# A change to a kernel

A Trainium2 kernel in raw Bass for eight cores. Each change is traced through the code before it is run; then its result is given, and at the end why.

## The inputs

From the reference program:

~~~python
D_MODEL = 1024
BATCH = 8
SEQ = 2048
DEPTH = 1
DEC_BATCH = 128
DEC_SEQ = 4
PAST_LEN = 16384
PAGE_SIZE = 128
N_META = 16
POOL_WINDOWS = (2, 4, 8, 16)
N_POOL_GROUPS = len(POOL_WINDOWS)
POOL_W = D_MODEL // 2
POOL_GC = POOL_W // N_POOL_GROUPS
POOL_BUF = max(POOL_WINDOWS) - 1
CONV_W = D_MODEL - POOL_W
CONV_HEADS = 4
CONV_K = 3
CONV_BUF = CONV_K - 1
MIX_W = POOL_W + CONV_W
IN_W = POOL_W + 3 * CONV_W
D_FF = 4 * D_MODEL
EPS = 1e-6
kernel_name = "hymba_pool_shortconv_decode_step"
def setup_inputs(seed: int = 0) -> dict:
    key = jax.random.key(seed)
    ks = jax.random.split(key, 16)
    f32 = jnp.float32
    n = lambda k, s, sc: jax.random.normal(k, s, f32) * sc
    return {
        "x_prompt": n(ks[0], (BATCH, SEQ, D_MODEL), 1.0),
        "x_sample": n(ks[1], (DEC_BATCH, DEC_SEQ, D_MODEL), 1.0),
        "state_pool": n(ks[2], (DEPTH, DEC_BATCH, POOL_BUF, POOL_W), 1.0),
        "state_conv": n(ks[3], (DEPTH, DEC_BATCH, CONV_BUF, CONV_W), 1.0),
        "meta_tokens": n(ks[4], (N_META, D_MODEL), 1.0),
        "norm1_g": 1.0 + n(ks[5], (DEPTH, D_MODEL), 0.05),
        "w_in": n(ks[6], (DEPTH, D_MODEL, IN_W), D_MODEL ** -0.5),
        "pool_w": n(ks[7], (DEPTH, N_POOL_GROUPS, POOL_GC, POOL_GC), POOL_GC ** -0.5),
        "pool_scale": 1.0 + n(ks[8], (DEPTH, POOL_W), 0.1),
        "conv_w": n(ks[9], (DEPTH, CONV_K, CONV_W), CONV_K ** -0.5),
        "w_out": n(ks[10], (DEPTH, MIX_W, D_MODEL), MIX_W ** -0.5),
        "norm2_g": 1.0 + n(ks[11], (DEPTH, D_MODEL), 0.05),
        "w1": n(ks[12], (DEPTH, D_MODEL, D_FF), D_MODEL ** -0.5),
        "w2": n(ks[13], (DEPTH, D_FF, D_MODEL), D_FF ** -0.5),
        "final_g": 1.0 + n(ks[14], (D_MODEL,), 0.05),
    }
~~~

## The kernel

This version passes the check below. Parts that the changes do not touch are left out, as marked.

~~~python
import contextlib
import numpy as np
import concourse.bass as bass
import concourse.mybir as mybir
from concourse.bass_utils import run_bass_kernel_spmd
F32 = mybir.dt.float32
BF16 = mybir.dt.bfloat16
U8 = mybir.dt.uint8
ALU = mybir.AluOpType
AF = mybir.ActivationFunctionType
N_CORES = 8
D = 1024
# ... lines 13 to 20 left out
NG = len(PROMPT_COLS)
LAST = NG - 1
SKIP = tuple(NMETA if g == 0 else 0 for g in range(NG))
CSKIP = tuple(NMETA - 2 if g == 0 else 0 for g in range(NG))
SCOLS = tuple(NS if g == LAST else 0 for g in range(NG))
M_OUT = tuple(PROMPT_COLS[g] + SCOLS[g] for g in range(NG))
N_IN = tuple(SKIP[g] + M_OUT[g] for g in range(NG))
NB = max(N_IN)
H = 16
# ... lines 30 to 32 left out
TM = M_OUT[LAST] // 2
UP7 = tuple(range(2, 19))
DOWN7 = (1, 2, 3, 4, 6, 7, 8, 9, 11, 12, 13, 14, 16, 17)
# ... lines 36 to 41 left out
    def wait_ge(self, sem, count):
        if count > self.passed.get(id(sem), 0):
            self.queue.wait_ge(sem, count)
            self.passed[id(sem)] = count
def build_nc():
# ... lines 47 to 61 left out
    yg = [dout("y%d" % g, [4, 128, 2, M_OUT[g]] if g < LAST else [2, 2, 128, 4, TM]) for g in range(NG)]
# ... lines 63 to 98 left out
    WS = carve(4 * 4, F32)
# ... lines 100 to 114 left out
    carve(4 * M_OUT[LAST] * 4, F32)
    CV0 = carve(2 * NB * 4, F32, "p (t n) -> p t n", t=2, at=CV_OFF)
    CV1 = carve(2 * NB * 4, F32, "p (t n) -> p t n", t=2, at=UBS_OFF)
    CVL = carve(4 * M_OUT[LAST] * 4, F32, "p (t n) -> p t n", t=4, at=CV_OFF)
# ... lines 119 to 145 left out
    ASUM_OFF, XSUM_OFF, RT_OFF = CV_OFF, CV_OFF + 3 * HALF, CV_OFF + 6 * HALF
    RT = [carve(NB * 4, F32, at=RT_OFF + j * NB * 4) for j in range(4)]
# ... lines 148 to 156 left out
    TSQ = carve(2 * M_OUT[LAST] * 4, F32, "p (t n) -> p t n", t=2, at=RT_OFF)
# ... lines 158 to 164 left out
    def cvbuf(g, p):
        return CVL[:, 2 * p:2 * p + 2, :] if g == LAST else (CV0, CV1)[p]
# ... lines 167 to 174 left out
    def sums_at(off, g):
        h = M_OUT[g] // 2
        return [carve(4 * h * 2, BF16, "p (k n) -> p k n", k=4, at=off + j * 4 * h * 2) for j in range(4 if g == LAST else 3)]
    def xsums(i):
        t = sums_at(XSUM_OFF, i % NG)
        return {1: t[0], 2: t[1], 4: t[2], 3: t[3] if i % NG == LAST else xhalves(i % NG)[0][1]}
# ... lines 181 to 205 left out
    for i in range(NSTEP - 3):
        ROUND += [("D", i, u) for u in range(2)] if i in DOWN7 else [("d", i, p) for p in DORDER[i]]
# ... lines 208 to 212 left out
    for kind, g, p in ROUND:
        unit = (kind, g, p)
        if kind in "UD":
# ... lines 216 to 218 left out
            for first, q in BANKS[unit].items():
                BEFORE[unit + (first,)] = [held[q]] if q in held else []
                held[q] = unit + (first,)
# ... lines 222 to 233 left out
    def bank(kind, i, u, first):
        return psall[:, 512 * BANKS[kind, i, u][first]:512 * BANKS[kind, i, u][first] + M_OUT[i % NG]]
    def ups(i):
        return 2 * sum(j < i for j in UP7)
    def downs(i):
        return 2 * sum(j < i for j in DOWN7)
# ... lines 240 to 263 left out
    with contextlib.ExitStack() as st:
# ... lines 265 to 309 left out
        def lifted(n, q):
            return raised, 4 * (n - 1) + (11, 12, 22, 21).index(q) + 1
# ... lines 312 to 319 left out
        def emptied(kind, g, p, first=0):
            if kind == "U":
                n = ups(g) + p + 1
                return lifted(n, 21) if first == 1 else built(n, 12 if first == 5 else 11)
            if kind == "D":
                return added(downs(g) + p + 1, {1: 4, 5: 3, 2: 2}[first])
            if kind == "u":
                return (u_out_v, p + 1) if g == 0 else (u_taken, p + 1) if g == 1 else (u_out_a, 2 * (g - 2) + p + 1) if g < LAST else (us_out, p + 1)
            if kind == "c":
                return (c_out_v, 2 * g + p + 1) if g < 2 else (c_out_a, 2 * (g - 2) + p + 1) if g < LAST else (cs_out, p + 1)
# ... lines 330 to 348 left out
        def _(queue):
# ... lines 350 to 373 left out
            L = H + PROMPT_COLS[LAST]
# ... lines 375 to 390 left out
            for j in range(2):
                e.wait_ge(t_scaled, j + 1)
                queue.dma_start(out=yg[LAST][0, j], in_=OUT[0][:, 4 * j:4 * j + 4, :]).then_inc(y_out, 16)
            e.wait_ge(t_scaled, 3)
            queue.dma_start(out=yg[LAST][1, 0], in_=OUT[1][:, 0:4, :]).then_inc(y_out, 16)
# ... lines 396 to 401 left out
        def _(queue):
# ... lines 403 to 481 left out
            def mixed_chunk(g, k):
                if k == 0:
                    e.wait_ge(pool0_done, g + 1)
                    if g == LAST:
                        e.wait_ge(spool, 1)
                elif k < 4:
                    e.wait_ge(pool_done, 3 * g + k)
                    if g == LAST:
# ... lines 490 to 527 left out
            def product(kind, i, u, j, first, w, x, done):
                h, out = M_OUT[i % NG] // 2, bank(kind, i, u, first)
                for t in range(2):
                    for k in range(4):
                        ins = queue.matmul(out=out[:, t * h:(t + 1) * h], lhsT=rows(w, k)[:, t * 128:(t + 1) * 128], rhs=x[:, k, 0:h],
                                           start=(j == first and t + k == 0), stop=(t == 1 and k == 3), skip_group_check=True)
# ... lines 534 to 619 left out
            def tail_up(half, p):
                lo, h = half * TM, p // 2
                ps = claim("f", NSTEP - 1 + half, p)
                for t in range(2):
                    f = 2 * (p % 2) + t
                    for k in range(8):
                        ins = queue.matmul(out=ps[:, t, 0:TM], lhsT=W1H[1][h][:, k, f * 128:(f + 1) * 128], rhs=H2[LAST][:, k, lo:lo + TM],
# ... lines 627 to 719 left out
            for i in range(NSTEP - 3):
                if i in DOWN7:
# ... lines 722 to 816 left out
        def free_a2(e, i, p):
# ... lines 818 to 827 left out
            else:
                before = min(i, NSTEP - 1) - 2
                if before in DOWN7:
# ... lines 831 to 836 left out
        def _(queue):
# ... lines 838 to 909 left out
            def scan(g, c):
# ... lines 911 to 914 left out
                if g == 0:
                    e.wait_ge(scan0_done, c)
                    first = s[:, H - 1:H]
                else:
                    e.wait_ge(ws_kept, i - 2)
                    if g < LAST or c == 1:
                        e.wait_ge(ws_kept, i - 1)
                    e.wait_ge(pool_done, i - 1)
                    first = WS[:, c:c + 1]
                if g == LAST and c > 1:
                    e.wait_ge(spool, SPOOL[c])
                queue.tensor_tensor_scan(out=s[:, H:L], data0=u[:, H:L], data1=u[:, H - w:L - w], initial=first, op0=ALU.add, op1=ALU.subtract).then_inc(scan_done, 1)
# ... lines 927 to 933 left out
            def spool0():
# ... lines 935 to 937 left out
                queue.tensor_tensor(out=MD[0][:, 0, PROMPT_COLS[LAST]:M_OUT[LAST]], in0=UBS[:, 0, 224:288], in1=UBS[:, 0, 240:304], op=ALU.subtract).then_inc(spool, 1)
            def spool_end(c):
                levels = c + 1
                e.wait_ge(spool, SPOOL[c] + levels + 1)
                queue.tensor_tensor(out=MD[0][:, c, PROMPT_COLS[LAST]:M_OUT[LAST]], in0=PT[(levels - 1) % 2][:, 240:304], in1=PT[levels % 2][:, 240:304],
# ... lines 943 to 948 left out
            def conv_stap(c, j):
                n = PROMPT_COLS[LAST]
# ... lines 951 to 953 left out
            def y_out_pair(g, p):
                c0, n = 2 * p, M_OUT[g]
                e.wait_ge(b_full, 2 * g + p + 1)
                for c in (c0, c0 + 1):
                    e.wait_ge(tap[c], taps(g + 1))
                    if g == LAST:
# ... lines 960 to 986 left out
                e.wait_ge(spool, 16)
                e.wait_ge(pool_done, 15)
                e.wait_ge(y_done, 10)
                for done in (npp_out, nps_out, ncp_out, ncs_out):
                    e.wait_ge(done, 16)
            def weight_sum(dst, w, s1, s2, j):
                (a11, a12), (a21, a22) = w
                p, q, op = {1: (a21, a22, ALU.add), 2: (s1, a11, ALU.subtract), 4: (a12, s2, ALU.subtract), 3: (a11, a21, ALU.subtract)}[j]
                return queue.tensor_tensor(out=dst, in0=p, in1=q, op=op)
            def sum_w1(b, u, j):
                for h in range(2):
                    e.wait_ge(w1_in[b % 2][h], 16 * (b // 2 + 1))
                if b == 0:
                    region_free(e)
                if j == 3:
                    e.wait_ge(*w1_ready(b, u, 1))
                    if b == 0:
                        e.wait_ge(f_full, 8)
                    elif b == NBLK - 1:
                        e.wait_ge(up_last_full, ups(NG * b))
                else:
                    if b:
                        e.wait_ge(up_last_full, ups(NG * b - 1) + u + 1)
                    if j > 1:
                        e.wait_ge(*w1_ready(b, u, j // 2))
                weight_sum(w1s(b, u, j)[0], w1q(b, u), WS1[u][1], WS1[u][2], j).then_inc(w1_diff if j == 3 else w1_sum, 1)
            def sum_w2(b, u, j):
                e.wait_ge(w2_in[u], 16 * (b + 1))
                e.wait_ge(w2_in[2 + u], 16 * (b + 1))
                if j == 3:
                    e.wait_ge(*w2_ready(b, u, 1))
                    if b < NBLK - 1:
                        e.wait_ge(d_full, plain(NG * b) + DORDER[NG * b].index(2 + u) + 1)
                    else:
                        e.wait_ge(up_last_full, ups(NG * b))
                else:
                    if b:
                        e.wait_ge(down_last_full, downs(NG * b - 1) + u + 1)
                    else:
                        region_free(e)
                        for v in range(4):
                            e.wait_ge(*squared(1, v))
                    if j > 1:
                        e.wait_ge(*w2_ready(b, u, j // 2))
                pieces = w2s(b, u, j)
                if len(pieces) == 1:
                    weight_sum(pieces[0], w2q(u), WS2[u][1], WS2[u][2], j).then_inc(w2_diff if j == 3 else w2_sum, 1)
                else:
                    (a11, a12), (a21, a22) = w2q(u)
                    for k in range(2):
                        ins = queue.tensor_tensor(out=pieces[k], in0=a12[:, 2 * k:2 * k + 2, :], in1=WS2[u][2][:, 2 * k:2 * k + 2, :], op=ALU.subtract)
                    ins.then_inc(w2_sum, 1)
            def column_sum(x, t, j):
                (b11, b12), (b21, b22) = x
                p, q, op = {3: (b22, b12, ALU.subtract), 2: (t[3], b11, ALU.add), 1: (b22, t[2], ALU.subtract), 4: (b21, t[2], ALU.subtract)}[j]
                return queue.tensor_tensor(out=t[j], in0=p, in1=q, op=op)
            def sum_x(i, j):
                g = i % NG
                e.wait_ge(applied, 8 * (3 + g) + 8)
                if j != 3 or g == LAST:
                    e.wait_ge(stat_full, 10)
                    if ups(i):
                        e.wait_ge(up_last_full, ups(i))
                elif g < 2:
                    e.wait_ge(f_full, 4 * g + 4)
                if j == 2:
                    e.wait_ge(*x_ready(i, 3))
                elif j != 3:
                    e.wait_ge(*x_ready(i, 2))
                column_sum(xhalves(g), xsums(i), j).then_inc(x_diff if j == 3 else x_sum, 1)
            def sum_a(i, j):
                for p in range(4):
                    hidden(e, i, p)
                n = downs(i) // 2
                if j == 3:
                    e.wait_ge(y_done, 10)
                else:
                    e.wait_ge(stat_full, 10)
                    if n:
                        e.wait_ge(down_last_full, 2 * n)
# ... lines 1067 to 1073 stand in the diff
                t = kept(u, part)[:, 0:m]
                e.wait_ge(*upped(n + 1, j))
                e.wait_ge(*took(n + 1, part))
                queue.tensor_tensor(out=t, in0=bank("U", i, u, first), in1=t, op=ALU.add).then_inc(made, 1)
            def add_down(i, u, j):
                g, h, n = i % NG, M_OUT[i % NG] // 2, downs(i) + u
                first, k, c = {1: (1, 0, 0), 5: (5, 1, 1), 6: (1, 0, 1), 2: (2, 0, 0), 3: (5, 0, 1), 7: (1, 1, 1), 4: (1, 1, 0)}[j]
                x = xcols(g, 4 * k + 2 * u, 4 * k + 2 * u + 2)[:, :, c * h:(c + 1) * h]
                e.wait_ge(*downed(n + 1, j))
                if j in (2, 3, 7):
                    e.wait_ge(*added(n + 1, {2: 1, 3: 6, 7: 5}[j]))
                queue.tensor_tensor(out=x, in0=bank("D", i, u, first).rearrange("p (t n) -> p t n", t=2), in1=x, op=ALU.add).then_inc(down_last_added if j == 4 else down_added, 1)
            def square(i, p, m, lo, n):
                e.wait_ge(relu_done, relus(i) + p + 1)
                free_a2(e, i, p)
                r = rbuf(i, p)[:, :, 0:n]
                queue.tensor_tensor(out=A2[m][:, 2 * p:2 * p + 2, lo:lo + n], in0=r, in1=r, op=ALU.mult).then_inc(squared_v, 1)
            def tail_add(half, p):
                i = 4 * half + p
                x = X[LAST][:, 2 * p:2 * p + 2, half * TM:half * TM + TM]
                e.wait_ge(t_full, i + 1)
                queue.tensor_tensor(out=x, in0=tail_pair(p)[:, :, 0:TM], in1=x, op=ALU.add).then_inc(t_added, 1)
            def tail_scale(half, j):
                y = OUT[half][:, 4 * j:4 * j + 4, :]
                e.wait_ge(t_rs, half + 1)
                e.wait_ge(t_gain_a, 8 + 4 if half else 4 * j + 4)
                if half and j:
                    e.wait_ge(t_gain_p, 4)
                queue.tensor_tensor(out=y, in0=y, in1=PSP[2][:, half, 0:TM].unsqueeze(1).to_broadcast([128, 4, TM]), op=ALU.mult).then_inc(t_scaled, 1)
            queue.memset(ONES, 1.0 / D).then_inc(ones_set, 1)
            queue.memset(ONES32, 1.0 / D).then_inc(ones32_set, 1)
            queue.memset(ZERO, 0.0).then_inc(zero_set, 1)
            e.wait_ge(cst_in, 16)
            for c in range(4):
                queue.tensor_scalar(out=PSC[:, c:c + 1], in0=psc[:, c:c + 1], scalar1=1.0 / POOL_WIN[c], scalar2=None, op0=ALU.mult).then_inc(psc_set, 1)
            for j in range(4):
                gain(0, 2 * j)
                gain(0, 2 * j + 1)
                halves(0, j, j + 1)
            cast_win0(1)
            cast_win0(2)
            cast_win0(5)
            cast_win0(7)
            gain(1, 1)
            u_out(0)
            u_out(1)
            gain(1, 4)
            scan0(1)
            scan0(2)
            gain(1, 6)
            gain(1, 7)
            add_square(1, 6, 4)
            add_square(2, 7, 5)
            halves(1, 0, 7, 6)
            add_half(0, 7)
            add_half(1, 8)
            scan(0, 1)
            c_out(0, 0)
            pool(0, 1)
            scan(0, 2)
            scale_u(0)
            scale_u(1)
            scan0(3)
            pool(0, 2)
            scan(0, 3)
            c_out(0, 1)
            pool(0, 3)
            z_out(0, 0)
            z_out(0, 1)
            conv_tap(0, 0, 1)
            conv_tap(0, 0, 2)
            c_out(1, 0)
            conv_tap(0, 2, 1)
            conv_tap(0, 3, 1)
            conv_tap(0, 1, 1)
            conv_tap(0, 2, 2)
            conv_tap(0, 1, 2)
            conv_tap(0, 3, 2)
            conv_rms(e, queue, 0, 1)
            c_out(1, 1)
# ... lines 1154 to 1338 left out
            square(1, 1, 1, 0, M_OUT[1])
            for j in (1, 2, 4):
                sum_w1(0, 1, j)
            def down_first(i):
                add_down(i, 0, 1)
                add_down(i, 0, 5)
                b = i // NG
                add_down(i, 0, 6)
                if i in (1, 2, 7, 12):
                    sum_x(i + 2, 3)
                if i == 17:
                    apply(10, 4)
                else:
                    sum_x(i + 2, 2)
                add_down(i, 0, 2)
                add_down(i, 0, 3)
                if i % NG == 3:
                    sum_w1(b + 1, 0, 4)
                if i == 17:
                    apply(10, 5)
                add_down(i, 0, 7)
                add_down(i, 1, 1)
                add_down(i, 1, 5)
                add_down(i, 0, 4)
                add_down(i, 1, 6)
                if i == 17:
                    apply(10, 6)
                else:
                    sum_x(i + 2, 1)
                add_down(i, 1, 2)
                add_down(i, 1, 3)
                if i % NG == 3:
                    sum_w1(b + 1, 0, 3)
                add_down(i, 1, 7)
            for i in range(NSTEP - 3):
                b, last = i // NG, i % NG == LAST
                if i == 0:
                    sum_w1(0, 0, 3)
                    sum_w1(0, 1, 3)
                    add_mlp(0, 0)
                    for k in range(3):
                        apply(9, k)
                    sum_x(2, 3)
                    sum_x(2, 2)
                    add_mlp(0, 2)
                    for k in range(3, 6):
                        apply(9, k)
                    sum_x(2, 1)
                    add_mlp(0, 1)
                    apply(9, 6)
                    apply(9, 7)
                    sum_w2(0, 0, 1)
                    sum_x(2, 4)
                    add_mlp(0, 3)
                    sum_w2(0, 0, 2)
                    sum_w2(0, 0, 4)
                    sum_w2(0, 0, 3)
                elif i in DOWN8:
                    add_mlp(i, 0)
                    sum_x(i + 2, 2)
                    sum_x(i + 2, 1)
                    sum_w2(b, 0, 1)
                    add_mlp(i, 2)
                    sum_w2(b, 0, 2)
                    sum_w2(b, 0, 4)
                    sum_w2(b, 0, 3)
                    sum_x(i + 2, 4)
                    add_mlp(i, 1)
                    sum_w2(b, 1, 1)
                    sum_w2(b, 1, 2)
                    sum_w2(b, 1, 4)
                    add_mlp(i, 3)
                    sum_w2(b, 1, 3)
                else:
                    down_first(i)
                    if i % NG == 3:
                        sum_w1(b + 1, 1, 1)
                    sum_x(i + 2, 4)
                    add_down(i, 1, 4)
                if i + 1 in DOWN7:
# ... lines 1419 to 1427 stand in the diff
                    sum_w1(b + 1, 1, 2)
                    sum_w1(b + 1, 1, 4)
                    sum_w1(b + 1, 1, 3)
                if i == 0:
                    for j in (1, 2, 4, 3):
                        sum_w2(0, 1, j)
                if i + 1 in DOWN7:
                    sum_a(i + 1, 1)
                    sum_a(i + 1, 4)
                if i == 16:
                    for k in range(4):
                        apply(10, k)
                if i > 14:
                    fold_sum(e, queue, i - 5)
                if i % NG == 2 and b < NBLK - 1:
                    sum_w1(b + 1, 0, 1)
                make(i + 2, 1, 11)
                make(i + 2, 1, 12)
                if i > 14:
                    low_part(e, queue, i - 5)
                make(i + 2, 1, 22)
                if i % NG == 2 and b < NBLK - 1:
                    sum_w1(b + 1, 0, 2)
            down_first(17)
            apply(10, 7)
            add_down(17, 1, 4)
            add_mlp(18, 0)
            for k in range(3):
                apply(11, k)
            add_mlp(18, 1)
            apply(11, 3)
            apply(11, 4)
            fold_sum(e, queue, 12)
            apply(11, 5)
            low_part(e, queue, 12)
            add_mlp(18, 2)
            apply(11, 6)
            add_squares(e, queue, 13, 1)
            apply(11, 7)
            add_mlp(18, 3)
            apply(12, 0)
            apply(12, 1)
            add_squares(e, queue, 13, 2)
            square(19, 0, 1, 0, TM)
            add_squares(e, queue, 13, 3)
            for k in range(2, 5):
                apply(12, k)
            square(20, 0, 1, TM, TM)
            low_part(e, queue, 13)
            for k in range(5, 8):
                apply(12, k)
            for p in range(4):
                tail_add(0, p)
                apply(13, p)
            tail_add(1, 0)
            apply(13, 4)
            tail_add(1, 1)
            apply(13, 5)
            apply(13, 6)
            tail_add(1, 2)
            apply(13, 7)
            tail_add(1, 3)
            tail_scale(0, 0)
            tail_scale(0, 1)
            tail_scale(1, 0)
            tail_scale(1, 1)
        @block.scalar
        def _(queue):
            e = Engine(queue)
            def gain(g, k):
                e.wait_ge(cst_in, 16)
                e.wait_ge(x_in[g][k // 2], 16)
                queue.activation(out=H2[g][:, k:k + 1, :], in_=X[g][:, k:k + 1, :], func=AF.Copy, scale=g1T[:, k:k + 1]).then_inc(gained_a, 1)
            def square_piece(g, j):
                e.wait_ge(x_in[g][j], 16)
                if g:
                    e.wait_ge(stat_full, 1)
                queue.activation(out=SQ4[j][:, :, 0:N_IN[g]], in_=X[g][:, 2 * j:2 * j + 2, :], func=AF.Square).then_inc(first_sq, 1)
            def cast_win0(k):
                e.wait_ge(win0_in[k // 2], 16)
# ... lines 1508 to 1549 left out
                queue.copy(out=U1[:, 2 * p:2 * p + 2, H:H + N_IN[1]], in_=PSP[pair("u", 1, p)][:, :, 0:N_IN[1]]).then_inc(u_taken, 1)
            def u_halo_copy(g, p):
                c0, L = 2 * p, H + PROMPT_COLS[g]
                e.wait_ge(*(u_out_v, 2 * g + p + 1) if g < 2 else (u_out_a, 2 * (g - 2) + p + 1))
                if g:
                    r = 0 if g == 1 else g
                    e.wait_ge(pool_done, 3 * r + 2 * p + 1)
                    if p == 0:
                        e.wait_ge(pool0_done, r + 1)
                queue.copy(out=ubuf(g + 1)[:, c0:c0 + 2, 0:H], in_=ubuf(g)[:, c0:c0 + 2, L - H:L]).then_inc(u_halo, 1)
            def keep_ws(g, c):
                L, i = H + PROMPT_COLS[g], 3 * g + c - 1
                e.wait_ge(scan_done, i + 1)
                queue.copy(out=WS[:, c:c + 1], in_=PT[i % 2][:, L - 1:L]).then_inc(ws_kept, 1)
            def tap0(g, c):
                p, n = c // 2, PROMPT_COLS[g]
                e.wait_ge(z_done, 2 * g + p + 1)
                if g == 0:
                    e.wait_ge(stat_full, 2)
                else:
                    e.wait_ge(z_halo[c], g)
                    e.wait_ge(y_done, 7 if g == LAST else 2 * (g - 1) + p + 1)
                queue.activation(out=cvbuf(g, p)[:, c % 2, 0:n], in_=ZB[:, c, H - 2:H - 2 + n], func=AF.Copy, scale=cw[:, 0, c:c + 1]).then_inc(tap[c], 1)
            def stap0(c):
                n = PROMPT_COLS[LAST]
                e.wait_ge(z_done, 9 + c // 2)
                e.wait_ge(sc_in, 16)
                queue.activation(out=CVL[:, c, n:n + NS], in_=ZBS[:, c, 0:NS], func=AF.Copy, scale=cw[:, 0, c:c + 1]).then_inc(stap[c], 1)
            def z_halo_copy(g, c):
                L = H + PROMPT_COLS[g]
                e.wait_ge(tap[c], taps(g) + 3)
                queue.copy(out=ZB[:, c, H - 2:H], in_=ZB[:, c, L - 2:L]).then_inc(z_halo[c], 1)
            def u_out(g, p):
                c0, n = 2 * p, PROMPT_COLS[g]
                ps = PSP[pair("u", g, p)]
                e.wait_ge(u_full, 2 * g + p + 1)
                r = 0 if g == 2 else g - 1
                e.wait_ge(pool_done, 3 * r + 2 * p + 1)
                if p == 0:
                    e.wait_ge(pool0_done, r + 1)
                e.wait_ge(u_halo, 2 * (g - 1) + p + 1)
                queue.copy(out=UB[:, c0:c0 + 2, H:H + n], in_=ps[:, :, 0:n]).then_inc(u_out_a, 1)
                if SCOLS[g]:
                    e.wait_ge(y_done, 8)
                    queue.copy(out=UBS[:, c0:c0 + 2, 240:304], in_=ps[:, :, n:n + NS]).then_inc(us_out, 1)
            def c_out(g, p):
                c0, n = 2 * p, PROMPT_COLS[g]
                ps = PSP[pair("c", g, p)]
                e.wait_ge(c_full, 2 * g + p + 1)
                e.wait_ge(z_halo[c0], g)
                e.wait_ge(z_halo[c0 + 1], g)
                queue.copy(out=ZB[:, c0:c0 + 2, H:H + n], in_=ps[:, :, 0:n]).then_inc(c_out_a, 1)
                if SCOLS[g]:
                    queue.copy(out=ZBS[:, c0:c0 + 2, 32:96], in_=ps[:, :, n:n + NS]).then_inc(cs_out, 1)
            def scale_pool_w(q):
                e.wait_ge(pwf_in, 16)
                e.wait_ge(psc_set, 4)
                queue.activation(out=PWS[:, q, :], in_=PWF[:, q, :], func=AF.Copy, scale=PSC[:, q:q + 1]).then_inc(pws_set, 1)
            def fold_out(q):
                e.wait_ge(fold_full, q + 1)
                queue.copy(out=WOUT[:, q, :].rearrange("p (t n) -> p t n", t=2), in_=PSP[3]).then_inc(wout_folded, 1)
            def spool_less(c):
                levels = c + 1
                e.wait_ge(spool, SPOOL[c] + levels)
                queue.activation(out=PT[levels % 2][:, 240:304], in_=UBS[:, c, 240:304], func=AF.Copy, scale=-float(POOL_WIN[c])).then_inc(spool, 1)
            def relu(i, p, n):
                e.wait_ge(f_full, firsts(i) + p + 1)
                if i == 0:
                    e.wait_ge(o_full, 16)
                if p > 1 or i in (1, NSTEP):
                    e.wait_ge(*squared(i if p > 1 else i - 1, p - 2 if p > 1 else p + 2))
                if i == NSTEP - 1 and p == 0:
                    e.wait_ge(up_last_full, ups(15))
                queue.activation(out=rbuf(i, p)[:, :, 0:n], in_=PSP[pair("f", i, p)][:, :, 0:n], func=AF.Relu).then_inc(relu_done, 1)
            def square(i, p, m, lo, n):
                e.wait_ge(relu_done, relus(i) + p + 1)
                free_a2(e, i, p)
                queue.activation(out=A2[m][:, 2 * p:2 * p + 2, lo:lo + n], in_=rbuf(i, p)[:, :, 0:n], func=AF.Square).then_inc(squared_a, 1)
            def relu_square(i, p):
                n = M_OUT[i % NG]
# ... lines 1630 to 1636 stand in the diff
                if n == 0:
# ... lines 1638 to 1646 stand in the diff
                if q == 21:
                    e.wait_ge(up_last_full, n + 1)
                    y = bank("U", i, u, 1)
                else:
                    e.wait_ge(*built(n + 1, q))
                    y = kept(u, {11: 1, 12: 6, 22: 5}[q])[:, 0:m]
                queue.activation(out=y, in_=y, func=AF.Relu).then_inc(rectified, 1)
            def raise_(i, u, q):
                n, m = ups(i) + u, M_OUT[i % NG]
                h = m // 2
                y = bank("U", i, u, 1) if q == 21 else kept(u, {11: 1, 12: 6, 22: 5}[q])[:, 0:m]
                f, c = divmod(q - 11, 10)
                e.wait_ge(rectified, 4 * n + (11, 12, 22, 21).index(q) + 1)
                free_a2(e, i, 0)
# ... lines 1661 to 1666 stand in the diff
                if v:
                    sq(v, 3)
                rectify(i, 0, 11)
                raise_(i, 0, 11)
                rectify(i, 0, 12)
                take(i, 1, 1)
                raise_(i, 0, 12)
                take(i, 1, 5)
                rectify(i, 0, 22)
                raise_(i, 0, 22)
                take(i, 1, 6)
                if v:
                    high(v)
                rectify(i, 0, 21)
                raise_(i, 0, 21)
                for q in (11, 12, 22, 21):
                    rectify(i, 1, q)
                    raise_(i, 1, q)
            def tail_square(half, p):
                i = 4 * half + p
                e.wait_ge(t_added, i + 1)
                if half == 0 and p == 0:
                    e.wait_ge(raised, 4 * ups(19))
                if half == 0 and p in (1, 2):
                    e.wait_ge(sum_chain, chain(13) + 3)
                if p == 3:
                    e.wait_ge(t_sum, (1, 4)[half])
                queue.activation(out=tail_squares(half, p), in_=X[LAST][:, 2 * p:2 * p + 2, half * TM:half * TM + TM], func=AF.Square).then_inc(t_sq, 1)
            def tail_gain(half, k):
                e.wait_ge(t_added, 4 * half + k // 2 + 1)
                queue.activation(out=OUT[half][:, k:k + 1, :], in_=X[LAST][:, k:k + 1, half * TM:half * TM + TM], func=AF.Copy, scale=fgT[:, k:k + 1]).then_inc(t_gain_a, 1)
            def tail_log(half):
                e.wait_ge(stat_full, 15 + half)
                e.wait_ge(*(t_rs, 1) if half else (rs_done, 16))
                queue.activation(out=RS[:, 0:TM], in_=PSP[2][:, half, 0:TM], func=AF.Ln, bias=EPS).then_inc(t_ln, 1)
            def tail_rms(half):
                e.wait_ge(t_ln, half + 1)
                queue.activation(out=PSP[2][:, half, 0:TM], in_=RS[:, 0:TM], func=AF.Exp, scale=-0.5).then_inc(t_rs, 1)
            queue.dma_start(out=CST, in_=cst_d).then_inc(cst_in, 16)
            e.wait_ge(ones32_set, 1)
            queue.activation(out=RS[:, 0:8], in_=ONES32[:, 0:8], func=AF.Ln, bias=EPS).then_inc(ln_done, 1)
            for j in range(4):
                square_piece(0, j)
            cast_win0(0)
            e.wait_ge(ln_done, 1)
            log_rms(0)
            cast_win0(3)
            first_rms(0, 1)
            cast_win0(4)
            cast_win0(6)
            first_rms(0, 2)
            gain(1, 0)
            square_piece(1, 0)
            gain(1, 2)
            gain(1, 3)
            square_piece(1, 1)
            gain(1, 5)
            square_piece(1, 2)
            square_piece(1, 3)
            take_u(0)
            take_u(1)
            u_halo_copy(0, 0)
            u_halo_copy(0, 1)
            keep_ws(0, 1)
            log_rms(1)
            first_rms(1, 1)
            first_rms(1, 2)
            keep_ws(0, 2)
            u_halo_copy(1, 0)
            keep_ws(0, 3)
            u_halo_copy(1, 1)
            tap0(0, 0)
            for q in range(4):
                scale_pool_w(q)
            tap0(0, 2)
            tap0(0, 3)
            z_halo_copy(0, 0)
            tap0(0, 1)
            z_halo_copy(0, 2)
            z_halo_copy(0, 1)
# ... lines 1747 to 1922 left out
            queue.dma_start(out=yg[LAST][1, 1], in_=OUT[1][:, 4:8, :]).then_inc(y_out, 16)
        @block.gpsimd
        def _(queue):
# ... lines 1926 to 1952 left out
            def tail_gain(k):
                e.wait_ge(t_added, 4 + k // 2 + 1)
                queue.tensor_scalar(out=OUT[1][:, k:k + 1, :], in0=X[LAST][:, k:k + 1, TM:2 * TM], scalar1=fgT[:, k:k + 1], scalar2=None, op0=ALU.mult).then_inc(t_gain_p, 1)
# ... lines 1956 to 2054 left out
~~~

## The check

Each version is built for the chip and then run in the instruction-level simulator with its race detector on. The run must end, and the outputs must be finite and agree with the reference within bounds. A version can fail by a data race, a semaphore race, a deadlock, NaN or inf, wrong values, a read of memory that it has not written, or a refusal by the build. The simulator fills memory that was never written with NaN and refuses most reads of bytes that still belong to an earlier tile.

## Change 1, to the kernel above

~~~diff
--- before.py
+++ after.py
@@ -1067,7 +1067,7 @@
                     e.wait_ge(*a_ready(i, 3 if j == 2 else 2))
                 column_sum(ahalves(i), asums(i), j).then_inc(a_sum, 1)
             def kept(u, first):
-                return RT[{1: (0, 3), 5: (1, 0), 6: (2, 1)}[first][u]]
+                return RT[{1: (0, 3), 5: (1, 0), 6: (2, 2)}[first][u]]
             def make(i, u, q):
                 n, m = ups(i) + u, M_OUT[i % NG]
                 j, first, part = {11: (2, 2, 1), 12: (3, 5, 6), 22: (7, 1, 5)}[q]
@@ -1419,9 +1419,13 @@
                     sum_a(i + 1, 3)
                 make(i + 2, 0, 11)
                 make(i + 2, 0, 12)
-                if i + 1 in DOWN7:
+                if (i + 2) % NG == LAST:
+                    make(i + 2, 0, 22)
                     sum_a(i + 1, 2)
-                make(i + 2, 0, 22)
+                else:
+                    if i + 1 in DOWN7:
+                        sum_a(i + 1, 2)
+                    make(i + 2, 0, 22)
                 if i in (2, 3):
                     sum_x(i + 3, 3)
                 if i % NG == 3:
@@ -1630,7 +1634,7 @@
                 relu(i, p, n)
                 square(i, p, i % 2, 0, n)
             def kept(u, first):
-                return RT[{1: (0, 3), 5: (1, 0), 6: (2, 1)}[first][u]]
+                return RT[{1: (0, 3), 5: (1, 0), 6: (2, 2)}[first][u]]
             def take(i, u, j):
                 n, m = ups(i) + u, M_OUT[i % NG]
                 e.wait_ge(*upped(n + 1, j))
@@ -1638,9 +1642,9 @@
                     e.wait_ge(stat_full, 10)
                     e.wait_ge(rs_done, 12)
                 if u and j > 1:
-                    e.wait_ge(*lifted(n, {5: 11, 6: 22}[j]))
+                    e.wait_ge(*lifted(n, {5: 11, 6: 12}[j]))
                 elif n > 1:
-                    e.wait_ge(*(lifted(n - 1, 11 if u else 12) if u or j == 6 else lifted(n, {1: 22, 5: 12}[j])))
+                    e.wait_ge(*(lifted(n - 1, 11 if u else 22) if u or j == 5 else lifted(n, {1: 22, 6: 12}[j])))
                 queue.copy(out=kept(u, j)[:, 0:m], in_=bank("U", i, u, 5 if j == 5 else 1)).then_inc(taken, 1)
             def rectify(i, u, q):
                 n, m = ups(i) + u, M_OUT[i % NG]
@@ -1661,6 +1665,25 @@
                 out = A2[i % 2][:, 4 * f + 2 * u:4 * f + 2 * u + 2, c * h:(c + 1) * h]
                 queue.activation(out=out, in_=y.rearrange("p (c n) -> p c n", c=2), func=AF.Square).then_inc(raised, 1)
             def up_units(i, v=None):
+                if i % NG == LAST:
+                    take(i, 0, 1)
+                    take(i, 0, 5)
+                    take(i, 0, 6)
+                    rectify(i, 0, 11)
+                    raise_(i, 0, 11)
+                    take(i, 1, 1)
+                    rectify(i, 0, 12)
+                    take(i, 1, 5)
+                    raise_(i, 0, 12)
+                    rectify(i, 0, 22)
+                    take(i, 1, 6)
+                    raise_(i, 0, 22)
+                    rectify(i, 0, 21)
+                    raise_(i, 0, 21)
+                    for q in (11, 12, 22, 21):
+                        rectify(i, 1, q)
+                        raise_(i, 1, q)
+                    return
                 take(i, 0, 1)
                 take(i, 0, 5)
                 take(i, 0, 6)
~~~

### Trace

1. The hunks, in order.
- Vector `kept`: part 6 of unit u=1 moves from `RT[1]` to `RT[2]`.
- Vector loop: when `(i + 2) % NG == LAST`, `make(i + 2, 0, 22)` moves ahead of `sum_a(i + 1, 2)`, and the `DOWN7` guard goes. Semaphores `made` and `a_sum` are involved.
- Scalar `kept`: the same slot move.
- Scalar `take`: u=1, j=6 waits for quadrant 12 instead of 22. For u=0, j=5 and j=6 exchange forms, and j=5 now names quadrant 22.
- Scalar `up_units`: a separate order for `LAST` steps, without the `v` work (`sq`, `high`).

2. Slots after the change. `RT[{1: (0, 3), 5: (1, 0), 6: (2, 2)}[first][u]]` gives u=0: part 1 in RT0, part 5 in RT1, part 6 in RT2. It gives u=1: part 1 in RT3, part 5 in RT0, part 6 in RT2. In `make`, q=11 uses part 1, q=12 part 6, q=22 part 5. So RT0 alternates between quadrant 11 of u=0 and quadrant 22 of u=1. RT1 holds only quadrant 22 of u=0, RT2 holds quadrant 12 of both units, and RT3 holds quadrant 11 of u=1. Both copies of `kept` agree, so `make`, `take`, `rectify` and `raise_` address the same bytes.

3. Does each `take` wait for the last reader of its slot? `lifted(n, q)` is `raised` at least `4 * (n - 1)` plus the quadrant's place, so with n the zero-based unit it names the previous unit.
- First step, i=2: n=0 has no earlier occupant and takes the two startup waits. With n=1, j=1 writes RT3 for the first time. j=5 writes RT0 and waits `lifted(1, 11)`, `raised` at 1, which is quadrant 11 of unit 0. j=6 writes RT2 and waits `lifted(1, 12)`, `raised` at 2, which is quadrant 12 of unit 0.
- Next step, n=2: j=1 writes RT0 after `lifted(2, 22)`, 7, quadrant 22 of unit 1. j=5 writes RT1 after `lifted(1, 22)`, 3, quadrant 22 of unit 0, its previous occupant. j=6 writes RT2 after `lifted(2, 12)`, 6, quadrant 12 of unit 1.
- n=3: j=1 writes RT3 after `lifted(2, 11)`, 5, quadrant 11 of unit 1.
- Last step, i=18: n=32 and 33. n=32 waits 127, 123 and 126; n=33 waits 125, 129 and 130, the same pattern.
Every slot's last read is the Square in `raise_`, which increments `raised`; each wait covers exactly it.

4. Do the counts still mean the same quadrants? `raised` and `rectified` are bumped in the order 11, 12, 22, 21 for u=0 and then for u=1, in both branches of `up_units`. `taken` is bumped 1, 5, 6 for u=0 and then 1, 5, 6 for u=1. Scalar instructions are the only printed increments of these three. The Trainium skill's PSUM page states that the ScalarE queue is strict FIFO, and the slot hazards carry semaphore waits besides. `made` keeps 11, 12, 22 per unit. `a_sum` keeps 3, 2, 1, 4. No wait changes its meaning.

5. Can the scalar stream block on itself? In the ordinary branch `take(i, 1, 5)` follows `raise_(i, 0, 12)`, so `raised` already has quadrant 11 ahead of it. `take(i, 1, 6)` follows both `raise_` calls for 12 and 22. In the `LAST` branch `take(i, 1, 5)` follows `raise_(i, 0, 11)`, and `take(i, 1, 6)` follows `raise_(i, 0, 12)`. Their waits name exactly 11 and 12, so every needed increment is earlier on the queue. Had `take(i, 1, 6)` kept its wait on 22 here, it would sit before `raise_(i, 0, 22)`; the slot move removes that.

6. Could the earlier takes close a cycle through TensorE? `take(i, 1, 5)` and `take(i, 1, 6)` now precede the raises of 12 and 22 of unit 0, so products of U(i,1) must not need those raises. `emptied` for "U" returns `lifted(n, 21) if first == 1 else built(n, 12 if first == 5 else 11)`. Freeing a bank therefore needs `made` from the vector engine, or raise 21. Raise 21 of unit 0 came after all three takes of unit 1 in the old order too, so nothing before those takes could depend on it. Raises 12 and 22 free no bank by themselves. The consumers of A2[i] need all quadrants and belong to the later down product of step i, not to U(i,1). The bank assignment itself is left out, but the returned conditions suffice for this point.

7. Can the vector move block? With NG = 5 (`DOWN7` omits 0, 5, 10, 15), `(i + 2) % 5 == 4` holds at i=2, 7, 12 in `range(17)`. Then i+1 is 3, 8, 13, all in `DOWN7`, so dropping the guard calls nothing extra. `make(i + 2, 0, 22)` now waits for product 7 of U(i+2,0) before `sum_a(i + 1, 2)` is issued. Its x sums 3, 2, 1 and 4 are issued earlier in the same iteration or before. Could a down unit needing a-sum 2 stand ahead of product 7? A whole D unit also needs a-sums 1 and 4, which always followed `make(i + 2, 0, 22)`, so one placed ahead would have been stuck in the old order as well. `ROUND` lists whole units; the loop that issues products is left out, so finer interleaving cannot be excluded on the page.

8. Does `make(i + 2, 0, 22)` also need a take that is now late? It waits `took(n + 1, 5)`, from `take(i, 0, 5)`, which still stands at the head of `up_units`. `rectify(i, 0, 22)` waits for that make, which no longer sits behind `sum_a(i + 1, 2)`. The vector engine's next needs, u=1 makes, wait on takes 1, 6 and 5 of unit 1, all issued without any u=1 make.

9. Does the dropped `v` work leave a waiter? `LAST` up steps within `range(2, 19)` are 4, 9 and 14. The loop's final-norm vector work includes `fold_sum(e, queue, i - 5)` and `low_part(e, queue, i - 5)`, each under `if i > 14`, beside `make(i + 2, ...)`, hence beside up steps 17 and 18. Neither has remainder 4. The call sites of `up_units` are left out, but the printed schedule puts no statistics in steps 4, 9 or 14.

10. Other uses of the RT bytes. `TSQ` starts at `RT_OFF`, and the first tail square waits `raised` at `4 * ups(19)`, after every kept slot has been read. At the start, n=0 waits `stat_full` 10 and `rs_done` 12 before any RT write on that queue. RT2 was already written by u=0 in every step, so no new region or operand kind appears.

11. Weighing. The riskiest access is `take(i, 1, 6)` overwriting RT2 so soon after quadrant 12 of unit 0; `lifted(n, {5: 11, 6: 12}[j])` closes it, and `lifted(n, {1: 22, 6: 12}[j])` closes the next reuse. What remains is the unprinted product order on TensorE and the `v` arguments, which could only produce a hang. The forecast is that the version passes.

Verdict before the run: it passes the check (chance of passing: 87 in 100).

### Result

The version passed the check. It also gave the right result on a Trainium2 chip.

## Why change 1 passed

A near version deadlocked:

~~~text
DeadlockException: Deadlock detected!
simulate(): machine quiescent with 5 timeline(s) still parked — deadlock:
  Core 0: ACT waits for an instruction of its own.
  Core 0: ACT is stuck at I-8448 (EventSemaphore, just before kernel.py:1644): raised (Sem189) is 18 and must be >= 19. ACT I-8451 (Activation, kernel.py:1662) would add 1, but comes 3 instructions after this wait, on the same engine; 117 more instructions would add to it.
[cut]
~~~

From that version to this one:

~~~diff
--- before.py
+++ after.py
@@ -1068,5 +1068,5 @@
                 column_sum(ahalves(i), asums(i), j).then_inc(a_sum, 1)
             def kept(u, first):
-                return RT[{1: (0, 3), 5: (1, 0), 6: (2, 1)}[first][u]]
+                return RT[{1: (0, 3), 5: (1, 0), 6: (2, 2)}[first][u]]
             def make(i, u, q):
                 n, m = ups(i) + u, M_OUT[i % NG]
@@ -1420,7 +1420,11 @@
                 make(i + 2, 0, 11)
                 make(i + 2, 0, 12)
-                if i + 1 in DOWN7:
+                if (i + 2) % NG == LAST:
+                    make(i + 2, 0, 22)
                     sum_a(i + 1, 2)
-                make(i + 2, 0, 22)
+                else:
+                    if i + 1 in DOWN7:
+                        sum_a(i + 1, 2)
+                    make(i + 2, 0, 22)
                 if i in (2, 3):
                     sum_x(i + 3, 3)
@@ -1631,5 +1635,5 @@
                 square(i, p, i % 2, 0, n)
             def kept(u, first):
-                return RT[{1: (0, 3), 5: (1, 0), 6: (2, 1)}[first][u]]
+                return RT[{1: (0, 3), 5: (1, 0), 6: (2, 2)}[first][u]]
             def take(i, u, j):
                 n, m = ups(i) + u, M_OUT[i % NG]
@@ -1639,7 +1643,7 @@
                     e.wait_ge(rs_done, 12)
                 if u and j > 1:
-                    e.wait_ge(*lifted(n, {5: 11, 6: 22}[j]))
+                    e.wait_ge(*lifted(n, {5: 11, 6: 12}[j]))
                 elif n > 1:
-                    e.wait_ge(*(lifted(n - 1, 11 if u else 12) if u or j == 6 else lifted(n, {1: 22, 5: 12}[j])))
+                    e.wait_ge(*(lifted(n - 1, 11 if u else 22) if u or j == 5 else lifted(n, {1: 22, 6: 12}[j])))
                 queue.copy(out=kept(u, j)[:, 0:m], in_=bank("U", i, u, 5 if j == 5 else 1)).then_inc(taken, 1)
             def rectify(i, u, q):
~~~

The easiest place to break is the scalar queue's own order in the `LAST` branch. There `take(i, 1, 6)` stands before `raise_(i, 0, 22)`. It must therefore not overwrite a slot that quadrant 22 still uses.

The near version had that order with the old slots: part 6 of unit 1 shared `RT[1]` with part 5 of unit 0, so its take waited `lifted(n, 22)`. At the first `LAST` up step, i=4, n is 5, and `lifted(5, 22)` is 4*4+3 = 19. The four earlier units give 16 and quadrants 11 and 12 give 2, so `raised` stops at 18. The message shows this: "18 and must be >= 19", with an increment on ACT three instructions later on the same engine.

Here `6: (2, 2)` puts part 6 of both units in `RT[2]`, whose previous occupant is quadrant 12. The take waits `{5: 11, 6: 12}[j]`, that is 18, already issued. The next reuses are covered too: `RT[1]` by `lifted(n - 1, 22)` and `RT[2]` by `lifted(n, 12)`. Vector and scalar `kept` agree.

The deciding rule comes from the code and the message: a wait whose increments come from its own queue needs them issued ahead of it, and must still cover the slot's last reader.

The trace in hindsight. The forecast was right. Steps 3 and 5 decided it. Step 5 named the near version's fault: with the wait on 22 kept, the take "would sit before `raise_(i, 0, 22)`". The waits of step 3 recount correctly: 1, 2, then 7, 3, 6 and 5, and at the last step 127, 123, 126, 125, 129 and 130.

Steps 6, 7 and 9 rested on left-out lines: the bank assignment and the consumers of `A2`, the product order on TensorE, and the `v` arguments of `up_units`. The passing run settles those doubts against a hang or wrong values in the simulator; the chip run gave the right result.

To carry over. When takes into shared slots move ahead of squares on the same queue, compute each take's wait count against the increments issued before it, and check that the slot's remapped last reader is the one that count names.
